# A change to a kernel

A Trainium2 kernel in Tile. Each change is traced through the code before it is run; then its result is given, and at the end why.

## The inputs

From the reference program:

~~~python
D_MODEL = 1024
BATCH = 1
SEQ = 1024
DEPTH = 1
HEAD_DIM = 64
RWKV_HEADS = 16
RWKV_DIM = RWKV_HEADS * HEAD_DIM
DECAY_LORA = 64
AAA_LORA = 64
GATE_LORA = 160
GN_EPS = HEAD_DIM * 1e-5
RWKV_IN = 3 * RWKV_DIM + DECAY_LORA + AAA_LORA + GATE_LORA
DIL_GROUPS = ((128, 1), (512, 4), (2048, 16))
HEADS_PER_GROUP = 4
ATTN_HEADS = 3 * HEADS_PER_GROUP
ATTN_DIM = ATTN_HEADS * HEAD_DIM
ATTN_OUT_DIM = HEADS_PER_GROUP * HEAD_DIM
IN_SPLITS = (RWKV_DIM, RWKV_DIM, RWKV_DIM, DECAY_LORA, AAA_LORA, GATE_LORA,
             ATTN_DIM, ATTN_DIM, ATTN_DIM, D_MODEL, D_MODEL)
N_IN = RWKV_IN + 3 * ATTN_DIM + 2 * D_MODEL
MEM_LEN = 256
XATTN_HEADS = 4
XATTN_HEAD_DIM = D_MODEL // XATTN_HEADS
FFN_DIM = 4 * D_MODEL
NORM_EPS = 1e-6
kernel_name = 'hybrid_rwkv7_dilated_alibi_gated'
_drawn_inputs = setup_inputs
def setup_inputs(seed: int = 0) -> dict:
    key = jax.random.key(seed)
    ks = jax.random.split(key, 32)
    f32 = jnp.float32
    nrm = lambda k, shape, scale: jax.random.normal(k, shape, f32) * scale
    L = DEPTH
    return {
        'x': jax.random.normal(ks[0], (BATCH, SEQ, D_MODEL), f32),
        'mem': jax.random.normal(ks[1], (BATCH, MEM_LEN, D_MODEL), f32),
        'norm_mix_g': 1.0 + nrm(ks[2], (L, D_MODEL), 0.02),
        'w_in': nrm(ks[3], (L, D_MODEL, N_IN), D_MODEL ** -0.5),
        'shift_mu': jax.random.uniform(ks[4], (L, RWKV_IN), f32),
        'w0': jax.random.uniform(ks[5], (L, RWKV_DIM), f32, -5.0, 1.0),
        'w2': nrm(ks[6], (L, DECAY_LORA, RWKV_DIM), 0.1),
        'a0': nrm(ks[7], (L, RWKV_DIM), 0.1),
        'a2': nrm(ks[8], (L, AAA_LORA, RWKV_DIM), 0.1),
        'g2': nrm(ks[9], (L, GATE_LORA, RWKV_DIM), GATE_LORA ** -0.5),
        'k_k': 0.85 + nrm(ks[10], (L, RWKV_DIM), 0.05),
        'k_a': 1.0 + nrm(ks[11], (L, RWKV_DIM), 0.05),
        'r_k': nrm(ks[12], (L, RWKV_HEADS, HEAD_DIM), 0.1),
        'gn_w': 1.0 + nrm(ks[13], (L, RWKV_DIM), 0.02),
        'gn_b': nrm(ks[14], (L, RWKV_DIM), 0.02),
        'p_rwkv': nrm(ks[15], (L, RWKV_DIM, D_MODEL), RWKV_DIM ** -0.5),
        'p_attn': nrm(ks[16], (L, ATTN_OUT_DIM, D_MODEL), ATTN_OUT_DIM ** -0.5),
        'w_out': nrm(ks[17], (L, D_MODEL, D_MODEL), D_MODEL ** -0.5),
        'norm_x_g': 1.0 + nrm(ks[18], (L, D_MODEL), 0.02),
        'norm_mem_g': 1.0 + nrm(ks[19], (L, D_MODEL), 0.02),
        'xa_wq': nrm(ks[20], (L, D_MODEL, D_MODEL), D_MODEL ** -0.5),
        'xa_wkv': nrm(ks[21], (L, D_MODEL, 2 * D_MODEL), D_MODEL ** -0.5),
        'xa_wo': nrm(ks[22], (L, D_MODEL, D_MODEL), D_MODEL ** -0.5),
        'norm_ffn_g': 1.0 + nrm(ks[23], (L, D_MODEL), 0.02),
        'ffn_w1': nrm(ks[24], (L, D_MODEL, FFN_DIM), D_MODEL ** -0.5),
        'ffn_w2': nrm(ks[25], (L, FFN_DIM, D_MODEL), FFN_DIM ** -0.5),
        'norm_final_g': 1.0 + nrm(ks[26], (D_MODEL,), 0.02),
    }
def setup_inputs(seed=0):
    import zlib
    import numpy as np
    out = dict(_drawn_inputs(seed))
    spreads = {}
    factors = {'norm_mix_g': 4.315,
     'w2': 3.72,
     'a0': 4.51,
     'k_k': 28.34,
     'k_a': 3.465,
     'gn_w': 34.568,
     'gn_b': 38.099,
     'norm_x_g': 8.0,
     'norm_mem_g': 8.0,
     'norm_ffn_g': 15.519,
     'norm_final_g': 7.811}
    for name, (base, spread) in spreads.items():
        noise = np.random.default_rng([zlib.crc32(name.encode()), seed]).standard_normal(out[name].shape)
        drawn = base * np.exp(spread * noise) if base else spread * noise
        out[name] = __import__('jax').numpy.asarray(drawn.astype(out[name].dtype))
    for name, factor in factors.items():
        out[name] = (out[name] * factor).astype(out[name].dtype)
    return out
~~~

## The kernel

This version passes the check below. Parts that the changes do not touch are left out, as marked.

~~~python
import math
from contextlib import ExitStack
import concourse.bass as bass
import concourse.tile as tile
from concourse import mybir
from concourse.masks import make_identity
from concourse._compat import with_exitstack
F32 = mybir.dt.float32
F32R = mybir.dt.float32r
AF = mybir.ActivationFunctionType
ALU = mybir.AluOpType
AX = mybir.AxisListType
PSUM = bass.MemoryType.PSUM
DRAM = bass.MemoryType.DRAM
P = 128
D = 1024
S = 1024
H2 = 512
NK = 8
CH = 64
RWKV_IN = 3360
ADIM = 768
# ... lines 23 to 35 left out
def hybrid_layer(ctx, tc, x, mem, norm_mix_g, w_in, shift_mu, w0, w2, a0, a2, g2, k_k, k_a, r_k, gn_w, gn_b,
# ... lines 37 to 42 left out
    def nm(s):
        cnt[0] += 1
        return f"{s}_{cnt[0]}"
    const = ctx.enter_context(tc.tile_pool(name="const", bufs=1, reuse_waits="tile"))
    dram = ctx.enter_context(tc.tile_pool(name="dram", bufs=1, space=DRAM))
    xscr = dram.tile([D, S], F32, name="xscr")
    yscr = dram.tile([D, S], F32, name="yscr")
    gdscr = dram.tile([160, S], F32, name="gdscr")
    yascr = dram.tile([256, S], F32, name="yascr")
    gtscr = dram.tile([2 * D, S], F32, name="gtscr")
    uscr = dram.tile([16 * 7 * P, H2], F32, name="uscr")
    oscr = [[dram.tile([S, 132], F32, name=f"oscr{a}{b}") for b in range(3)] for a in range(2)]
    rings = {}
    mms, wn = [], [0]
    wp = ctx.enter_context(tc.tile_pool(name="wp", bufs=3, reuse_waits="tile"))
    wq, wrp = [], []
    act = ctx.enter_context(tc.tile_pool(name="act", bufs=8, reuse_waits="tile"))
    rings["A"] = rings["B"] = act
# ... lines 61 to 64 left out
    ident = const.tile([P, P], F32, name="ident")
    make_identity(nc, ident)
# ... lines 67 to 81 left out
    def wload(src, nk, m, lo_eng):
        sv = src.rearrange("(k p) c -> p k c", p=P)
        hi, lo = [], []
        for k0 in range(0, nk, 4):
            kn = min(4, nk - k0)
            raw = wrp[-1].tile([P, kn, m], F32, tag="wr", name=nm("wr"))
# ... lines 88 to 90 left out
            h = pool.tile([P, kn, m], F32R, tag="wh", name=nm("wh"))
            nc.scalar.copy(h, raw)
# ... lines 93 to 97 left out
    def mm3(ps, w, acts):
        n = len(acts)
        for k, (h, l, (ah, al)) in enumerate(zip(*w, acts)):
# ... lines 101 to 103 left out
    def mm(ps, lhsT, rhs, start=True, stop=True):
        return nc.tensor.matmul(ps, lhsT, rhs, start=start, stop=stop)
    def split(hi, lo, src, lo_eng=None):
        nc.scalar.copy(hi, src)
# ... lines 108 to 113 left out
    def product(w, acts, evac, m=P, n=H2):
        pa = acc_tile()
        ps = pa[0:m, 0:n]
        for k, (h, l, (ah, al)) in enumerate(zip(*w, acts)):
# ... lines 118 to 124 left out
    def weave(*streams):
        live = [[t0 + (t1 - t0) * 0.5 / n, i, (t1 - t0) / n, g] for i, (g, n, t0, t1) in enumerate(streams)]
# ... lines 127 to 133 left out
    def chain(*gens):
        for g in gens:
            yield from g
    nT = [[act_pair("AB"[h]) for h in range(2)] for k in range(NK)]
    pacc = ctx.enter_context(tc.tile_pool(name="pacc", bufs=2, space=PSUM, reuse_waits="tile"))
# ... lines 139 to 141 left out
        return pacc.tile([P, H2], F32, tag="acc", name=nm("acc"))
    with tc.tile_pool(name="n0", bufs=1, side="right", reuse_waits="tile") as n0, \
            tc.tile_pool(name="n0w", bufs=3, side="right", reuse_waits="tile") as n0w, \
            tc.tile_pool(name="n0r", bufs=2, side="right", reuse_waits="tile") as n0r, \
            tc.tile_pool(name="n0p", bufs=2, space=PSUM, reuse_waits="tile") as n0p:
# ... lines 147 to 153 left out
        for base, src in ((V_GMIX, norm_mix_g[0]), (V_W0, w0[0]), (V_A0, a0[0]), (V_KK, k_k[0]), (V_KA, k_a[0]),
# ... lines 155 to 162 left out
        rsb = n0.tile([P, S], F32, name="rsb")
        def squares(half):
            for j in range(4):
                i = half * 4 + j
                sq = n0w.tile([P, D], F32, tag="sq", name=nm("sq"), bufs=4)
                if j % 2:
                    nc.scalar.activation(sq, xt[i], AF.Square, accum_out=ss[:, i:i + 1])
                else:
                    nc.vector.tensor_tensor_reduce(sq, xt[i], xt[i], scale=1.0, scalar=0.0, op0=ALU.mult, op1=ALU.add,
                                                   accum_out=ss[:, i:i + 1])
        def spread(half):
# ... lines 174 to 176 left out
            for j in range(4):
                i = half * 4 + j
                rb = n0w.tile([P, P], F32, tag="rb", name=nm("rb"), bufs=4)
                nc.vector.tensor_copy(rb, ss[:, i:i + 1].broadcast_to([P, P]))
                mm(pr[:, j * P:(j + 1) * P], rb, ident)
            nc.vector.tensor_copy(rsb[:, half * H2:(half + 1) * H2], pr)
        def tiles(half):
            for d in range(NK):
                pt = n0p.tile([P, H2], F32, tag="t", name=nm("pt"), bufs=4)
                for j in range(4):
                    nc.tensor.transpose(pt[:, j * P:(j + 1) * P], xt[half * 4 + j][:, d * P:(d + 1) * P], ident)
                xs = n0w.tile([P, H2], F32, tag="xs", name=nm("xs"))
                nc.scalar.copy(xs, pt)
                nc.sync.dma_start(xscr[d * P:(d + 1) * P, half * H2:(half + 1) * H2], xs)
                tm = n0w.tile([P, H2], F32, tag="tm", name=nm("tm"))
                nc.vector.scalar_tensor_tensor(tm, pt, vec[:, V_GMIX + d:V_GMIX + d + 1],
                                               rsb[:, half * H2:(half + 1) * H2], op0=ALU.mult, op1=ALU.mult)
                (nc.vector.tensor_copy if d % 2 else nc.scalar.copy)(nT[d][half][0], tm)
# ... lines 195 to 199 left out
        nc.tensor.transpose(pv[:, 0:V_N], vr[0:V_N, :], ident[0:V_N, 0:V_N])
# ... lines 201 to 206 left out
        nc.vector.tensor_scalar(omm, vec[:, 0:26], -1.0, 1.0, op0=ALU.mult, op1=ALU.add)
        nc.vector.tensor_scalar(mul2[:, 1:2], mul2[:, 0:1], -1.0, 1.0, op0=ALU.mult, op1=ALU.add)
        nc.vector.tensor_scalar_mul(vx[:, 0:16], vec[:, V_W0:V_W0 + 16], 0.5)
        nc.vector.tensor_scalar_mul(hka, vec[:, V_KA:V_KA + 8], 0.5)
        nc.vector.tensor_scalar(omhka, vec[:, V_KA:V_KA + 8], -0.5, 1.0, op0=ALU.mult, op1=ALU.add)
# ... lines 212 to 214 left out
    rA = rctx.enter_context(tc.tile_pool(name="rA", bufs=2, side="right", reuse_waits="tile"))
    def att_evac(unit, buf, j, half, ps):
# ... lines 217 to 225 left out
        (nc.vector.tensor_copy if j == 1 else nc.scalar.copy)(o, i)
    def att_buf():
        return rA.tile([P, 4, S], F32, tag="A", name=nm("f"))
    UNITS = [(pp, g) for pp in range(2) for g in (1, 2, 0)]
    with tc.tile_pool(name="ra", bufs=1, side="right", reuse_waits="tile") as ra, \
            tc.tile_pool(name="rb", bufs=2, side="right", reuse_waits="tile") as rb, \
            tc.tile_pool(name="rr", bufs=2, side="right", reuse_waits="tile") as rr, \
            tc.tile_pool(name="r3", bufs=3, side="right", reuse_waits="tile") as r3, \
            tc.tile_pool(name="pms", bufs=3, space=PSUM, reuse_waits="tile") as pms, \
            tc.tile_pool(name="psc", bufs=2, space=PSUM, reuse_waits="tile") as psc, \
            tc.tile_pool(name="py", bufs=1, space=PSUM, reuse_waits="tile") as py:
        wrp.append(rr)
        mskA = ra.tile([P, P], mybir.dt.bfloat16, name="mskA")
        nc.gpsimd.memset(mskA, 1.0)
        for b0 in (0, 64):
            nc.gpsimd.affine_select(mskA[b0:b0 + 64, 0:64], mskA[b0:b0 + 64, 0:64], pattern=[[1, 64]],
                                    compare_op=ALU.is_ge, fill=0.0, base=-1, channel_multiplier=-1)
            nc.gpsimd.affine_select(mskA[b0:b0 + 64, 64:128], mskA[b0:b0 + 64, 64:128], pattern=[[1, 64]],
                                    compare_op=ALU.is_ge, fill=0.0, base=0, channel_multiplier=-1)
# ... lines 245 to 250 stand in the diff
            nc.scalar.activation(dst, ps, AF.Identity, scale=om)
            nc.vector.scalar_tensor_tensor(dst[:, 1:H2], ps[:, 0:H2 - 1], mu, dst[:, 1:H2], op0=ALU.mult, op1=ALU.add)
            if half == 0:
                nc.vector.tensor_scalar_mul(carry, ps[:, H2 - 1:H2], mu)
            else:
                nc.vector.tensor_tensor(dst[:, 0:1], dst[:, 0:1], carry, op=ALU.add)
        def c3(ap):
            return ap.rearrange("p (c t) -> p c t", t=CH)
        def vc(o, p):
            return vec[:, o + p:o + p + 1]
        st = {}
# ... lines 262 to 266 left out
        def low_rank(blk):
            c0, m = ((3072, 128), (3200, 128), (3328, 32))[blk]
            carry = rb.tile([P, 1], F32, tag="carry", name=nm("carry"), bufs=4)
            mu, om = (mul2[:, 0:1], mul2[:, 1:2]) if blk == 2 else (vec[:, 24 + blk:25 + blk], omm[:, 24 + blk:25 + blk])
            def evac(half, ps):
                hs = slice(half * H2, (half + 1) * H2)
                gt = r3.tile([P, H2], F32, tag="gt", name=nm("gt"), bufs=GTB)
                if blk == 2:
                    t = r3.tile([P, H2], F32, tag="sl", name=nm("sl"), bufs=1)
                    nc.scalar.copy(t[0:m, :], ps[m:2 * m, :])
# ... lines 277 to 279 left out
                if blk == 0:
                    nc.scalar.activation(gt[0:64, :], gt[0:64, :], AF.Tanh)
                    nc.scalar.copy(WD[0:64, hs], gt[0:64, :])
                    nc.scalar.copy(AD[64:128, hs], gt[64:128, :])
# ... lines 284 to 287 left out
                else:
                    nc.scalar.activation(gt[0:m, :], gt[0:m, :], AF.Tanh, scale=0.5)
                    nc.gpsimd.tensor_scalar(gt[0:m, :], gt[0:m, :], 0.5, 0.5, op0=ALU.mult, op1=ALU.add)
# ... lines 291 to 294 left out
            elif blk == 1:
                yield from dense(w_in2[:, c0:c0 + m], evac, m)
            else:
                w = []
                for k0 in (0, 4):
                    raw = wrp[-1].tile([P, 4, m], F32, tag="wr", name=nm("wr"))
                    nc.sync.dma_start(raw, w_in2[:, c0:c0 + m].rearrange("(k p) c -> p k c", p=P)[:, k0:k0 + 4, :])
                    h = wp.tile([P, 4, 2 * m], F32R, tag="wh", name=nm("wh"))
                    nc.scalar.copy(h[:, :, 0:m], raw)
# ... lines 304 to 316 left out
        def gate(blk):
            def evac(half, ps):
                gt = r3.tile([P, H2], F32, tag="gt", name=nm("gt"), bufs=GTB)
                nc.scalar.activation(gt, ps, AF.Tanh, scale=0.5)
                nc.gpsimd.tensor_scalar(gt, gt, 0.5, 0.5, op0=ALU.mult, op1=ALU.add)
                nc.sync.dma_start(gtscr[blk * P:(blk + 1) * P, half * H2:(half + 1) * H2], gt)
            yield from dense(w_in2[:, GATE0 + blk * P:GATE0 + (blk + 1) * P], evac)
        def proj(p, cols="rkv"):
            if p not in st:
                st[p] = d = {"rkv": [{}, {}]}
                wa = [(rb if i else wrp[-1]).tile([P, 2, P], dt, tag=("wr", "wa1", "wa2")[i], name=nm("wa"), bufs=1 if i else None)
                      for i, dt in enumerate((F32, F32R, F32R))]
                for j, src in enumerate((w2, a2)):
                    for b0 in (0, 64):
                        nc.sync.dma_start(wa[0][b0:b0 + 64, j, :], src[0, :, p * P:(p + 1) * P])
                nc.scalar.copy(wa[1], wa[0])
                nc.gpsimd.tensor_tensor(wa[2], wa[0], wa[1].bitcast(F32), op=ALU.subtract)
                d["wa"] = wa[1:]
            d = st[p]
            for tg in cols:
                j = "rkv".index(tg)
                carry = rb.tile([P, 1], F32, tag="carry", name=nm("carry"), bufs=4)
                def evac(half, ps):
                    t = rb.tile([P, H2], F32, tag=tg, name=nm(tg), bufs=2)
                    shiftmix(ps, t, half, vec[:, 8 * j + p:8 * j + p + 1], omm[:, 8 * j + p:8 * j + p + 1], carry)
                    d["rkv"][half][tg] = t
                yield from dense(w_in2[:, j * D + p * P:j * D + (p + 1) * P], evac)
        def att_gen(unit, fb):
            fb.append(att_buf())
            buf = fb[0]
            for j in range(3):
                c0 = RWKV_IN + j * ADIM + (unit[1] * 4 + unit[0] * 2) * 64
                yield from dense(w_in2[:, c0:c0 + P], lambda half, ps: att_evac(unit, buf, j, half, ps))
        def block_sum(ps, src):
            hi = r3.tile([P, H2], F32R, tag="sp", name=nm("sp"), bufs=1)
            nc.scalar.copy(hi, src)
            lo = r3.tile([P, H2], F32R, tag="sl", name=nm("sl"), bufs=1)
            nc.vector.tensor_tensor(lo, src, hi.bitcast(F32), op=ALU.subtract)
            mm(ps, bones_r, hi, True, False)
            mm(ps, bones_r, lo, False, True)
        def heads():
            return [slice(64 * h, 64 * h + 64) for h in range(2)]
        def both(fn):
            ps = pms.tile([P, 8, CH], F32, tag="m", name=nm("po"))
            for c in range(8):
                for h, hh in enumerate(heads()):
                    mm(ps[hh, c, :], *fn(c, h, hh))
            return ps
        def prep_a(p, half):
            d = st[p]
            hs = slice(half * H2, (half + 1) * H2)
            r, k, v = [d["rkv"][half].get(x) for x in "rkv"]
            wah, wal = d["wa"]
            d[half] = e = {}
            psw = pms.tile([P, H2], F32, tag="m", name=nm("psw"))
            psa = pms.tile([P, H2], F32, tag="m", name=nm("psa"))
            mm(psw, wah[:, 0, :], WD[:, hs], True, False)
# ... lines 374 to 394 stand in the diff
            yield
            kk = sq
            nc.vector.tensor_scalar_max(kk, pss, 1e-24)
            nc.scalar.activation(kk, kk, AF.Ln, scale=2.0 ** 20)
            nc.scalar.activation(kk, kk, AF.Exp, bias=l2b, scale=-0.5)
            yield
            nc.vector.scalar_tensor_tensor(kk, k, vc(V_KK, p), kk, op0=ALU.mult, op1=ALU.mult)
            nc.vector.scalar_tensor_tensor(sg, ta, 1.0, cs, op0=ALU.add, op1=ALU.mult)
            yield
            nc.gpsimd.tensor_scalar(ta, ta, hka[:, p:p + 1], omhka[:, p:p + 1], op0=ALU.mult, op1=ALU.add)
            nc.vector.tensor_tensor(k, k, ta, op=ALU.mult)
            yield
        def prep_b(p, half):
            d = st[p]
# ... lines 409 to 418 stand in the diff
            yield
            nc.vector.scalar_tensor_tensor(bk[:, :, 0, :], c3(kk), 0.5, c3(sg), op0=ALU.mult, op1=ALU.mult)
            nc.vector.tensor_tensor(bk[:, :, 1, :], c3(k), c3(Gi), op=ALU.mult)
            yield
            nc.vector.tensor_tensor(ar[:, :, 1, :], c3(r), c3(G), op=ALU.mult)
            e["gC"] = gC = rb.tile([P, 8, 1], F32, tag="gC", name=nm("gC"), bufs=4)
            nc.vector.tensor_copy(gC, c3(G)[:, :, CH - 1:CH])
            yield
            if half == 0:
                d["A"] = A = rA.tile([P, 16, 2, P], F32, tag="A", name=nm("A"))
                d["Am"] = A.rearrange("p c h t -> p (c h) t")
            A = d["A"]
            for q in range(2):
                pas = [pms.tile([P, 4, P], F32, tag="m", name=nm("pa")) for _ in range(2)]
                def pa(i, h):
                    return mm(pas[h][:, i, :], bk[64 * h:64 * h + 64, q * 4 + i, :, :],
                              ar[64 * h:64 * h + 64, q * 4 + i, :, :])
                first = pa(0, 1)
                with tc.issue_after(first.ins):
                    pa(0, 0)
                    for i in range(1, 4):
                        for h in range(2):
                            pa(i, h)
                c0 = half * 8 + q * 4
                for h in range(2):
                    nc.vector.tensor_tensor(A[:, c0:c0 + 4, h, :], pas[h],
# ... lines 445 to 451 stand in the diff
            uvp = UV.rearrange("p (q e) f -> p q e f", e=2)
# ... lines 453 to 459 stand in the diff
                    nc.tensor.transpose(pb[:, i, :], bk[:, q * 4 + i, :, :], ident)
                nc.scalar.copy(BK[:, q * 4:q * 4 + 4, :], pb)
                yield
            ps = both(lambda c, h, hh: (d["Am"][64:128, half * 16 + 2 * c + h, 0:64], UV[64:128, c, hh]))
            for hh in heads():
                nc.scalar.copy(UV[0:64, :, hh], ps[hh])
            yield
        def prep_c(p, half):
            d = st[p]
            r, k, v = [d["rkv"][half].get(x) for x in "rkv"]
            nc.vector.scalar_tensor_tensor(r, r, vc(V_RK, p), k, op0=ALU.mult, op1=ALU.mult)
            yield
            psb = pms.tile([P, H2], F32, tag="m", name=nm("psb"))
            block_sum(psb, r)
            yield
            d[half]["bv"] = bv = rb.tile([P, H2], F32, tag="bv", name=nm("bv"), bufs=3)
            nc.vector.tensor_tensor(bv, psb, v, op=ALU.mult)
            nc.gpsimd.tensor_scalar(bv, bv, 1.0, vc(V_GB, p), op0=ALU.mult, op1=ALU.add)
            yield
        def after_scan():
            return tc.issue_after(dve[-1].ins) if dve else ExitStack()
        def solve(p):
            Am = st[p]["Am"]
            L = Am[64:128, :, 0:32]
            tmp = Am[64:128, :, 32:64]
            for b in range(2):
                q0 = 32 * b
                with after_scan():
                    nc.vector.transpose(L[q0:q0 + 32], Am[q0:q0 + 32, :, q0:q0 + 32].rearrange("p m t -> p t m"))
                yield
            for s in range(1, 31):
                n = 31 - s
                tv = tmp[:, 0:n, 0:s]
                with after_scan():
                    nc.vector.tensor_tensor(tv, L[:, s + 1:32, s:s + 1].broadcast_to([64, n, s]),
                                     L[:, s:s + 1, 0:s].broadcast_to([64, n, s]), op=ALU.mult)
                    nc.vector.tensor_tensor(L[:, s + 1:32, 0:s], L[:, s + 1:32, 0:s], tv, op=ALU.add)
                yield
# ... lines 498 to 504 stand in the diff
                q0 = 32 * b
                with after_scan():
                    nc.vector.transpose(Am[q0:q0 + 32, :, q0:q0 + 32].rearrange("p m t -> p t m"), L[q0:q0 + 32])
                yield
            st[p]["XP"] = XP
        def solve_pe(p):
            Am, XP = st[p]["Am"], st[p]["XP"]
            for g in range(2):
                gs = slice(g * 16, g * 16 + 16)
                pp = pms.tile([P, 16, 32], F32, tag="m", name=nm("pp"))
                for e in range(2):
                    with tc.issue_after(mms[-1].ins):
                        for m in range(8 * e, 8 * e + 8):
                            mm(pp[32:64, m, :], Am[0:32, g * 16 + m, 32:64], XP[0:32, g * 16 + m, :])
                    if e:
                        nc.scalar.copy(XP[32:64, gs, :], pp[32:64])
                    yield
            for g in range(2):
                gs = slice(g * 16, g * 16 + 16)
                px = pms.tile([P, 16, 32], F32, tag="m", name=nm("px"))
                for e in range(2):
                    with tc.issue_after(mms[-1].ins):
                        for m in range(8 * e, 8 * e + 8):
                            mm(px[0:32, m, :], XP[32:64, g * 16 + m, :], Am[32:64, g * 16 + m, 32:64])
                    if e:
                        nc.scalar.copy(Am[0:32, gs, 32:64], px[0:32])
                    yield
# ... lines 532 to 543 stand in the diff
            yield
            pu = both(lambda c, h, hh: (Am[0:64, m0 + 2 * c + h, 0:64], UV[0:64, c, hh]))
            for hh in heads():
                nc.scalar.copy(UV[0:64, :, hh], pu[hh])
            yield
            pw = both(lambda c, h, hh: (Am[0:64, m0 + 2 * c + h, 0:64], WT[:, c, hh]))
            Wm = Am[0:64, m0:m0 + 16, 0:64].rearrange("p (c h) t -> p c h t", h=2)
            for h, hh in enumerate(heads()):
# ... lines 552 to 599 stand in the diff
            yield
            nc.vector.scalar_tensor_tensor(y, pm, -1.0 / 64, y, op0=ALU.mult, op1=ALU.add)
            nc.scalar.activation(q, y, AF.Square)
            yield
            pvv = pms.tile([P, H2], F32, tag="m", name=nm("pvv"))
            block_sum(pvv, q)
            yield
            nc.scalar.activation(q, pvv, AF.Ln, bias=eps_g, scale=1.0 / 64)
            nc.scalar.activation(q, q, AF.Exp, scale=-0.5)
            yield
            nc.vector.scalar_tensor_tensor(y, y, vc(V_GW, p), q, op0=ALU.mult, op1=ALU.mult)
# ... lines 611 to 643 stand in the diff
        fbuf = fb[0]
    SLOPES = [2.0 ** (-8.0 * (h + 1) / 12.0) for h in range(12)]
    def hsl(half):
        return slice(half * H2, (half + 1) * H2)
    hp = ctx.enter_context(tc.tile_pool(name="hp", bufs=1, reuse_waits="tile"))
    hT = [[hp.tile([P, H2], F32, name=f"h{d}_{hf}") for hf in range(2)] for d in range(NK)]
    bt = ctx.enter_context(tc.tile_pool(name="bt", bufs=4, reuse_waits="tile"))
    wn[0] = 0
    wrp.append(ctx.enter_context(tc.tile_pool(name="wr", bufs=3, reuse_waits="tile")))
    wq.append(ctx.enter_context(tc.tile_pool(name="wq", bufs=1, reuse_waits="tile")))
    ones = hp.tile([P, P], F32, name="ones")
    nc.gpsimd.memset(ones, 1.0)
    with tc.tile_pool(name="ab", bufs=2, side="right", reuse_waits="tile") as ab, \
            tc.tile_pool(name="yt", bufs=2, side="right", reuse_waits="tile") as ytp, \
            tc.tile_pool(name="aps", bufs=2, space=PSUM, reuse_waits="tile") as aps, \
            tc.tile_pool(name="apt", bufs=2, space=PSUM, reuse_waits="tile") as apt, \
            tc.tile_pool(name="apo", bufs=2, space=PSUM, reuse_waits="tile") as apo:
# ... lines 661 to 666 left out
        def mixture(On, half):
            bs = slice(half * 4, half * 4 + 4)
# ... lines 669 to 677 left out
            for g in range(3):
                nc.vector.tensor_tensor(den[:, g], e[:, g], On[g][:, bs, 130:132], op=ALU.mult)
# ... lines 680 to 682 left out
            for g in range(3):
                nc.vector.tensor_tensor(e[:, g], e[:, g], den[:, 0], op=ALU.mult)
                og = On[g][:, bs, 0:128].rearrange("p b (h d) -> p b h d", h=2)
                nc.vector.tensor_tensor(og, og, e[:, g].unsqueeze(3).broadcast_to([P, 4, 2, 64]), op=ALU.mult)
# ... lines 687 to 689 left out
        def y_attn(O, pp, half):
            pt = apt.tile([P, 4, P], F32, tag="t", name=nm("pty"))
            for q in range(4):
                nc.tensor.transpose(pt[:, q, :], O[:, half * 4 + q, 0:128], ident)
            pt = pt.rearrange("p e t -> p (e t)")
            if pp == 0:
                yc = ab.tile([P, H2], F32, tag="yc", name=nm("yc"), bufs=1)
                nc.scalar.copy(yc, pt)
                nc.sync.dma_start(yascr[0:P, hsl(half)], yc)
            else:
                if half == 0:
                    yb = rA.tile([P, 8, H2], F32R, tag="A", name=nm("yaT"))
# ... lines 702 to 705 left out
        def attend(unit, buf):
# ... lines 707 to 709 left out
            V = buf[:, 3, :].rearrange("p (b f) -> p b f", f=P)
            bias = ab.tile([P, 2, 256], F32, tag="bias", name=nm("bias"), bufs=2)
            for h in range(2):
                nc.gpsimd.tensor_scalar(bias[:, h, :], Tab, -SLOPES[h0 + h] * DILS[g] * 8.0, 0.0,
                                        op0=ALU.mult, op1=ALU.add)
# ... lines 715 to 718 left out
            def turn(q):
                pt = apt.tile([P, 4, P], F32, tag="t", name=nm("ptv"))
                for e in range(4):
                    b = q * 4 + e
                    nc.tensor.transpose(pt[:, e, :], vF[:, b * P:(b + 1) * P], ident)
                nc.scalar.copy(V[:, q * 4:q * 4 + 4, :], pt)
# ... lines 725 to 729 left out
            def scores(b):
                prev = before(b)
                lo = 0 if prev is not None else 128
                sc[b] = sS = ab.tile([P, 2, 256], F32, tag="sS", name=nm("sS"), bufs=2)
                nm2 = ab.tile([P, 2], F32, tag="nm", name=nm("nm"), bufs=4)
                for h in range(2):
                    pS = aps.tile([P, 256], F32, tag="s", name=nm("pS"))
                    hh = slice(64 * h, 64 * h + 64)
                    qb = qF[hh, b * P:(b + 1) * P]
                    if prev == b - 1:
                        mm(pS, qb, kF[hh, prev * P:prev * P + 256])
                    else:
                        if prev is not None:
                            mm(pS[:, 0:128], qb, kF[hh, prev * P:prev * P + P])
                        mm(pS[:, 128:256], qb, kF[hh, b * P:b * P + P])
# ... lines 745 to 751 left out
            def values(b):
                prev, sS = before(b), sc[b]
                kts = (0, 1) if prev is not None else (1,)
                PT = ab.tile([P, 4, P], F32, tag="PT", name=nm("PT"))
                pT = apt.tile([P, 4, P], F32, tag="t", name=nm("pT"))
                for h in range(2):
                    for kt in kts:
                        nc.tensor.transpose(pT[:, h * 2 + kt, :], sS[:, h, kt * P:(kt + 1) * P], ident)
                if prev is not None:
                    (nc.scalar.copy if b % 2 else nc.vector.tensor_copy)(PT, pT)
# ... lines 762 to 765 left out
                for h in range(2):
                    hh = slice(64 * h, 64 * h + 64)
                    for kt in kts:
                        mm(pO[:, hh], PT[:, h * 2 + kt, :], V[:, b if kt else prev, hh], kt == kts[0], kt == 1)
                (nc.vector.tensor_copy if b % 2 else nc.scalar.copy)(Og[:, b, 0:128], pO)
# ... lines 771 to 805 left out
        def y_gate(half, k):
            hs = hsl(half)
            if k == 0:
# ... lines 809 to 814 left out
                for b0 in (0, 32, 64):
                    nc.sync.dma_start(gb[b0:b0 + 32, :], gdscr[128:160, hs])
                nc.scalar.copy(gh[0:96, 1, :], gb[0:96, :])
# ... lines 818 to 820 left out
            kc = slice(k * P, (k + 1) * P)
            gw = [ytp.tile([P, 2, P], dt, tag=f"g2{i}", name=nm("g2")) for i, dt in enumerate((F32, F32R))]
            wl = ytp.tile([P, P], F32R, tag="g2l", name=nm("g2l"))
            nc.sync.dma_start(gw[0][:, 0, :], g2[0, 0:128, kc])
            for b0 in (0, 32, 64):
                nc.sync.dma_start(gw[0][b0:b0 + 32, 1, :], g2[0, 128:160, kc])
            split(gw[1][:, 0, :], wl, gw[0][:, 0, :])
            nc.scalar.copy(gw[1][0:96, 1, :], gw[0][0:96, 1, :])
# ... lines 829 to 834 left out
            mm(pg, gw[1][:, 0, :], gh[:, 0, :], True, False)
            mm(pg, gw[1][:, 0, :], gl, False, False)
            mm(pg, wl, gh[:, 0, :], False, False)
            mm(pg, gw[1][0:96, 1, :], gh[0:96, 1, :], False, True)
            nc.vector.tensor_tensor(yr, pg, yr, op=ALU.mult)
# ... lines 840 to 843 left out
        def rwkv_out(half, d):
            dc = slice(d * P, (d + 1) * P)
            w = wload(p_rwkv[0][:, dc], NK, P, nc.gpsimd)
            gt = bt.tile([P, H2], F32, tag="nt", name=nm("g1"))
            nc.sync.dma_start(gt, gtscr[dc, hsl(half)])
            yield from product(w, yT[half], lambda ps: nc.vector.tensor_tensor(hT[d][half], ps, gt, op=ALU.mult))
        def att_proj(unit, bufs):
            bufs.append(att_buf())
            for j in range(3):
                c0 = RWKV_IN + j * ADIM + (unit[1] * 4 + unit[0] * 2) * 64
                w = wload(w_in2[:, c0:c0 + P], NK, P, nc.gpsimd)
# ... lines 855 to 857 left out
        for ui, unit in enumerate(UNITS):
# ... lines 859 to 862 left out
            else:
# ... lines 864 to 866 left out
                weave((chain(*fill), 96, 0, 100), (attend(unit, fbuf), 31, *A5))
    rings["C"] = ctx.enter_context(tc.tile_pool(name="actC", bufs=8, reuse_waits="tile"))
    pms = ctx.enter_context(tc.tile_pool(name="bpms", bufs=4, space=PSUM, reuse_waits="tile"))
    def ms_tile():
        return pms.tile([P, H2], F32, tag="m", name=nm("ms"))
# ... lines 872 to 876 left out
    def attn_out(half, d):
        dc = slice(d * P, (d + 1) * P)
# ... lines 879 to 881 left out
        def evac(ps):
            nc.vector.tensor_tensor(gt, ps, gt, op=ALU.mult)
# ... lines 884 to 887 left out
        yield from product(w, [yaT[k][half] for k in range(2)], evac)
    attn_load(0)
    attn_load(1)
    xtp = rctx.enter_context(tc.tile_pool(name="xt", bufs=2, side="right", reuse_waits="tile"))
    mts = []
    def mem_load(i):
        pcs = []
        s1 = xtp.tile([P, 4], F32, tag="st", name=nm("ms1"), bufs=4)
        for e in range(2):
            t = xtp.tile([P, H2], F32, tag=("pth", "ptl")[e], name=nm("mt"))
            nc.sync.dma_start(t, mem2[i * P:(i + 1) * P, e * H2:(e + 1) * H2])
            sq = bt.tile([P, H2], F32, tag="nt", name=nm("sq"))
            nc.scalar.activation(sq, t, AF.Square, accum_out=s1[:, e:e + 1])
            pcs.append(t)
        nc.vector.tensor_tensor(s1[:, 0:1], s1[:, 0:1], s1[:, 1:2], op=ALU.add)
        rstd_small(s1[:, 0:1], s1[:, 0:1], eps_n)
        for t in pcs:
            nc.vector.tensor_scalar_mul(t, t, s1[:, 0:1])
        mts.append(pcs)
    for d in range(NK):
        for _ in chain(rwkv_out(1, d), attn_out(0, d)):
# ... lines 909 to 911 left out
    def sq_accum(ssq, h, first):
        if first:
            nc.scalar.activation(ssq, h, AF.Square)
        else:
            sq = bt.tile([P, H2], F32, tag="nt", name=nm("sq"))
            nc.scalar.activation(sq, h, AF.Square)
            nc.vector.tensor_tensor(ssq, ssq, sq, op=ALU.add)
    def rms(ssq, got, ps_tile):
        ps = ps_tile()
        for j in range(4):
            mm(ps[:, j:j + 1], ssq[:, j * P:(j + 1) * P], ones[:, 0:1])
# ... lines 923 to 926 left out
        for j in range(4):
            nc.vector.tensor_scalar_mul(rs[:, j * P:(j + 1) * P], ident, rt[:, j:j + 1])
        yield
        pr = ps_tile()
        for j in range(4):
            mm(pr[:, j * P:(j + 1) * P], ones, rs[:, j * P:(j + 1) * P])
        nc.scalar.copy(rs, pr)
        got.append(rs)
        yield
    def norm_gen(ssq, res, half, gcol, ring):
# ... lines 937 to 939 left out
        for d in range(NK):
            t = bt.tile([P, H2], F32, tag="nt", name=nm("nt"))
            nc.vector.scalar_tensor_tensor(t, hT[d][half], vec[:, gcol + d:gcol + d + 1], rs, op0=ALU.mult,
                                           op1=ALU.mult)
# ... lines 944 to 947 left out
    xps = rctx.enter_context(tc.tile_pool(name="xps", bufs=2, space=PSUM, reuse_waits="tile"))
    kb = rA.tile([P, 8, 2, 256], F32R, tag="A", name=nm("KT"))
# ... lines 950 to 974 left out
        yield from product(w, mact, evac, n=256)
    def mem_v(cb):
        vf = vfs.pop(0)
        pt = ms_tile()
        cs = slice((cb - 8) * P, (cb - 7) * P)
# ... lines 980 to 1007 left out
    vb = rA.tile([P, 2, 2, D], F32R, tag="A", name=nm("VT"))
# ... lines 1009 to 1027 left out
    def xatt(q, half, oh):
# ... lines 1029 to 1039 left out
            st = xtp.tile([P, 4], F32, tag="st", name=nm("st"), bufs=4)
# ... lines 1041 to 1060 left out
        def values(hd, e):
            po = xps.tile([P, H2], F32, tag="o", name=nm("po"))
            cs = slice((hd * 2 + e) * P, (hd * 2 + e + 1) * P)
# ... lines 1064 to 1105 left out
        return fs.tile([P, H2], F32, tag="sg", name=nm("sg"), bufs=7)
# ... lines 1107 to 1117 left out
        h = pool.tile([P, 4, P], F32R, tag="wh", name=nm("wh"))
# ... lines 1119 to 1123 left out
        return wrp[-1].tile([P, 4, P], F32, tag="wr", name=nm("ws"))
    def weights(views, early=False):
        a = [None if early else f_raw(v) for v in views]
        c = {}
        def get(j):
            if j < 2:
                return f_split(f_raw(views[j]) if early else a[j])
            if not c:
                c[3], c[2] = f_sum(), f_sum()
                nc.vector.tensor_tensor(c[3], a[2], a[3], op=ALU.add)
                nc.vector.tensor_tensor(c[2], c[3], a[0], op=ALU.subtract)
            if j in (2, 3):
                return f_split(c[j])
            if j == 4:
                c[4] = f_sum()
                nc.vector.tensor_tensor(c[4], a[0], a[2], op=ALU.subtract)
                w = f_split(c[4])
                c[6] = f_sum()
                nc.vector.tensor_tensor(c[6], a[1], c[2], op=ALU.subtract)
                return w
            return f_split(a[3] if j == 5 else c[6])
# ... lines 1145 to 1157 left out
    def add(dst, a, b, eng=None):
        (eng or nc.vector).tensor_tensor(dst, a, b, op=ALU.add)
    def up_evac(p, st, j):
# ... lines 1161 to 1163 left out
        ps = st["p", j]
# ... lines 1165 to 1203 left out
        elif j == 6:
# ... lines 1205 to 1210 left out
            t1, t2, t4 = [staged() for _ in range(3)]
# ... lines 1212 to 1221 left out
        ps = st["p", j]
# ... lines 1223 to 1314 left out
    b0, made = [[], []], []
# ... lines 1316 to 1325 left out
        return dict(st={}, w=weights(views), evac=evac, **kw)
# ... lines 1327 to 1337 left out
    def finish(d, half):
# ... lines 1339 to 1342 left out
        sq = staged().rearrange("p (j c) -> p j c", j=4)
# ... lines 1344 to 1427 left out
~~~

## The check

Each version is built for the chip and then run in the instruction-level simulator with its race detector on. The run must end, and the outputs must be finite and agree with the reference within bounds. A version can fail by a data race, a semaphore race, a deadlock, NaN or inf, wrong values, a read of memory that it has not written, or a refusal by the build. The simulator fills memory that was never written with NaN and refuses most reads of bytes that still belong to an earlier tile. Tile gives a tile its slot at its first write; tiles of one tag take their slots in the order in which the code first writes them, while other ready work may be reordered; a deadlock over slots is found when the kernel is built.

## Change 1, to the kernel above

~~~diff
--- before.py
+++ after.py
@@ -245,6 +245,8 @@
         smask = ra.tile([P, H2], mybir.dt.uint8, name="smask")
         nc.gpsimd.memset(smask, 1)
         nc.gpsimd.memset(smask.rearrange("p (c t) -> p c t", t=CH)[:, :, 0:1], 0)
+        id2 = ra.tile([P, 1, CH], F32, name="id2")
+        nc.vector.tensor_tensor(id2[:, 0, :], ident[:, 0:CH], ident[:, CH:P], op=ALU.add)
         WD = ra.tile([P, S], F32R, name="WD")
         AD = ra.tile([P, S], F32R, name="AD")
         def shiftmix(ps, dst, half, mu, om, carry):
@@ -374,21 +376,21 @@
             mm(psa, wah[:, 1, :], AD[:, hs], True, False)
             mm(psw, wal[0:64, 0, :], WD[0:64, hs], False, True)
             mm(psa, wal[64:128, 1, :], AD[64:128, hs], False, True)
-            e["sg"] = sg = r3.tile([P, H2], F32, tag="t0", name=nm("sg"), bufs=1)
+            e["sg"] = sg = r3.tile([P, H2], F32, tag="t0", name=nm("sg"), bufs=2)
             nc.scalar.activation(sg, psw, AF.Tanh, bias=hw0[:, p:p + 1], scale=0.5)
-            tt = r3.tile([P, 2, H2], F32, tag="t3", name=nm("ta"), bufs=2)
-            e["ta"], e["kk"] = ta, sq = tt[:, 0, :], tt[:, 1, :]
+            ta = r3.tile([P, H2], F32, tag="ta", name=nm("ta"), bufs=2)
+            e["kk"] = sq = r3.tile([P, H2], F32, tag="kk", name=nm("kk"), bufs=2)
             nc.scalar.activation(ta, psa, AF.Tanh, bias=ha0[:, p:p + 1], scale=0.5)
             yield
             nc.vector.tensor_scalar_add(sg, sg, 1.0)
-            cs = r3.tile([P, H2], F32, tag="t1", name=nm("cs"), bufs=1)
+            cs = r3.tile([P, H2], F32, tag="t1", name=nm("cs"), bufs=2)
             nc.vector.tensor_tensor_scan(cs, smask, sg, 0.0, op0=ALU.mult, op1=ALU.add)
             nc.scalar.activation(sq, k, AF.Square, scale=vc(V_KK, p))
             yield
             pss = pms.tile([P, H2], F32, tag="m", name=nm("pss"))
             block_sum(pss, sq)
             yield
-            e["G"] = G = r3.tile([P, H2], F32, tag="t2", name=nm("G"), bufs=1)
+            e["G"] = G = r3.tile([P, H2], F32, tag="t2", name=nm("G"), bufs=2)
             nc.scalar.activation(G, cs, AF.Exp, scale=-0.5 * CDEC)
             nc.scalar.activation(cs, cs, AF.Exp, scale=0.5 * CDEC)
             e["Gi"] = cs
@@ -409,10 +411,10 @@
             e = d[half]
             r, k, v = [d["rkv"][half].get(x) for x in "rkv"]
             sg, kk, G, Gi = e["sg"], e["kk"], e["G"], e["Gi"]
-            ara = r3.tile([P, 2, 8, CH], F32, tag="ar", name=nm("ar"), bufs=3)
+            ara = r3.tile([P, 2, 8, CH], F32, tag="ar", name=nm("ar"), bufs=2)
             e["ara"], e["ar"] = ara, ara.rearrange("p e c t -> p c e t")
             ar = e["ar"]
-            bk = r3.tile([P, 8, 2, CH], F32, tag="bk", name=nm("bk"), bufs=1)
+            bk = r3.tile([P, 8, 2, CH], F32, tag="bk", name=nm("bk"), bufs=2)
             nc.vector.scalar_tensor_tensor(ar[:, :, 0, 1:CH], c3(kk)[:, :, 1:CH], -1.0, c3(G)[:, :, 0:CH - 1],
                                            op0=ALU.mult, op1=ALU.mult)
             nc.vector.tensor_scalar_mul(ar[:, :, 0, 0:1], c3(kk)[:, :, 0:1], -1.0)
@@ -445,7 +447,7 @@
                                             mskA.unsqueeze(1).broadcast_to([P, 4, P]), op=ALU.mult)
                 yield
             nc.vector.tensor_tensor(bk, bk, gC.unsqueeze(3).broadcast_to([P, 8, 2, CH]), op=ALU.mult)
-            e["UV"] = UV = rb.tile([P, 8, P], F32, tag="UV", name=nm("UV"), bufs=3)
+            e["UV"] = UV = rb.tile([P, 8, P], F32, tag="UV", name=nm("UV"), bufs=2)
             pvt = pms.tile([P, 4, P], F32, tag="m", name=nm("pvt"))
             for q in range(4):
                 nc.tensor.transpose(pvt[:, q, :], v[:, q * P:(q + 1) * P], ident)
@@ -453,7 +455,7 @@
             nc.scalar.copy(uvp[64:128, :, 0, :], pvt[0:64])
             nc.vector.tensor_copy(uvp[64:128, :, 1, :], pvt[64:128])
             yield
-            e["BK"] = BK = rb.tile([P, 8, P], F32, tag="BK", name=nm("BK"), bufs=3)
+            e["BK"] = BK = rb.tile([P, 8, P], F32, tag="BK", name=nm("BK"), bufs=2)
             for q in range(2):
                 pb = pms.tile([P, 4, P], F32, tag="m", name=nm("pb"))
                 for i in range(4):
@@ -498,7 +500,7 @@
             lf = Am.rearrange("p m t -> p (m t)")
             with after_scan():
                 nc.vector.memset(lf[64:128, 0:32 * (P + 1) - P:P + 1], 1.0)
-                XP = r3.tile([64, 32, 32], F32, tag="t3", name=nm("XP"), bufs=2)
+                XP = r3.tile([64, 32, 32], F32, tag="XP", name=nm("XP"), bufs=1)
                 nc.vector.transpose(XP[0:32].rearrange("p m s -> p s m"), L[0:32].rearrange("p t s -> p s t"))
             yield
             for b in range(2):
@@ -532,12 +534,16 @@
         def post(p, half):
             d = st[p]
             Am = d["Am"]
-            ar, UV, BK = [d[half][x] for x in ("ar", "UV", "BK")]
+            ar, UV, BK, gC = [d[half][x] for x in ("ar", "UV", "BK", "gC")]
             m0 = half * 16
+            if half == 0:
+                d["S"] = rA.tile([P, 2, 4, 8, CH], F32, tag="A", name=nm("S"))
+            St = d["S"][:, half]
+            nc.gpsimd.tensor_tensor(St[:, 0], id2.broadcast_to([P, 8, CH]), gC.broadcast_to([P, 8, CH]), op=ALU.mult)
             pt = pms.tile([P, 4, P], F32, tag="m", name=nm("paT"))
             for q in range(4):
                 nc.tensor.transpose(pt[:, q, :], d[half]["ara"][:, 0, 2 * q:2 * q + 2, :], ident)
-            WT = r3.tile([64, 8, P], F32, tag="WT", name=nm("WT"), bufs=1)
+            WT = r3.tile([64, 8, P], F32, tag="bk", name=nm("WT"), bufs=2)
             wtp = WT.rearrange("p (q e) f -> p q e f", e=2)
             nc.scalar.copy(wtp[:, :, 0, :], pt[0:64])
             nc.vector.tensor_copy(wtp[:, :, 1, :], pt[64:128])
@@ -552,48 +558,42 @@
                 (nc.vector.tensor_copy if h else nc.scalar.copy)(Wm[:, :, h, :], pw[hh])
             yield
             ps = both(lambda c, h, hh: (Am[0:64, m0 + 2 * c + h, 0:64], BK[0:64, c, hh]))
-            nc.scalar.copy(ar[:, :, 0, :], ps)
+            nc.vector.tensor_tensor(St[:, 0], St[:, 0], ps, op=ALU.add)
+            yield
+            ps = both(lambda c, h, hh: (BK[:, c, hh], UV[:, c, hh]))
+            nc.scalar.copy(St[:, 2], ps)
             yield
             ps = both(lambda c, h, hh: (Am[0:64, m0 + 2 * c + h, 0:64], Am[0:64, m0 + 2 * c + h, 64:128]))
-            nc.vector.tensor_tensor(ar[:, :, 1, :], ar[:, :, 1, :], ps, op=ALU.add)
+            nc.vector.tensor_tensor(St[:, 1], ar[:, :, 1, :], ps, op=ALU.add)
+            yield
+            ps = both(lambda c, h, hh: (UV[:, c, hh], Am[:, m0 + 2 * c + h, 64:128]))
+            nc.scalar.copy(St[:, 3], ps)
             yield
         def scan(p, half):
             d = st[p]
-            Am = d["Am"]
-            ar, UV, BK, gC = [d[half][x] for x in ("ar", "UV", "BK", "gC")]
-            Z = d.get("Z")
+            St = d["S"][:, half]
             pY = py.tile([P, H2], F32, tag="y", name=nm("pY"))
             d["y", half] = pY
+            if half == 0:
+                d["Z"] = rb.tile([P, CH], F32, tag="Z", name=nm("Z"), bufs=3)
+                nc.gpsimd.memset(d["Z"], 0.0)
             for c in range(8):
-                m0 = half * 16 + c * 2
-                cs = slice(c * CH, (c + 1) * CH)
-                Zn = None
+                Z = d["Z"]
                 if half == 0 or c < 7:
                     pz = psc.tile([P, CH], F32, tag="s", name=nm("pz"))
                     for hh in heads():
-                        mm(pz[hh, :], BK[:, c, hh], UV[:, c, hh], True, Z is None)
-                    if Z is not None:
-                        for hh in heads():
-                            mm(pz[hh, :], ar[hh, c, 0, :], Z[hh, :], False, True)
-                    Zn = rb.tile([P, CH], F32, tag="Z", name=nm("Z"), bufs=4)
-                    if Z is None:
-                        dve.append(nc.vector.tensor_copy(Zn, pz))
-                    else:
-                        dve.append(nc.vector.scalar_tensor_tensor(Zn, Z, gC[:, c, :], pz, op0=ALU.mult, op1=ALU.add))
-                for h, hh in enumerate(heads()):
-                    mm(pY[hh, cs], UV[:, c, hh], Am[:, m0 + h, 64:128], True, Z is None)
-                if Z is not None:
-                    for hh in heads():
-                        mm(pY[hh, cs], Z[hh, :], ar[hh, c, 1, :], False, True)
+                        mm(pz[hh, :], St[hh, 0, c, :], Z[hh, :])
+                    d["Z"] = rb.tile([P, CH], F32, tag="Z", name=nm("Z"), bufs=3)
+                    dve.append(nc.vector.tensor_tensor(d["Z"], pz, St[:, 2, c, :], op=ALU.add))
+                for hh in heads():
+                    mm(pY[hh, c * CH:(c + 1) * CH], Z[hh, :], St[hh, 1, c, :])
                 yield
-                Z = Zn
-            d["Z"] = Z
         def gnorm(p, half):
             pY = st[p]["y", half]
             bv = st[p][half]["bv"]
-            tt = r3.tile([P, 2, H2], F32, tag="t3", name=nm("y"), bufs=2)
-            y, q = tt[:, 0, :], tt[:, 1, :]
-            nc.scalar.copy(y, pY)
+            y = r3.tile([P, H2], F32, tag="y", name=nm("y"), bufs=1)
+            q = r3.tile([P, H2], F32, tag="ta", name=nm("q"), bufs=2)
+            nc.vector.tensor_tensor(y, pY, st[p]["S"][:, half, 3].rearrange("p c t -> p (c t)"), op=ALU.add)
             yield
             pm = pms.tile([P, H2], F32, tag="m", name=nm("pm"))
             block_sum(pm, y)
@@ -611,33 +611,37 @@
             nc.gpsimd.tensor_tensor(y, y, bv, op=ALU.add)
             nc.sync.dma_start(yscr[p * P:(p + 1) * P, half * H2:(half + 1) * H2], y)
             yield
-        W = dict(sp=(0, 10), po=(11, 24), s0=(24, 38), s1=(39, 56), g0=(40, 52), g1=(60, 72),
-                 a0=(0, 12), b0=(13, 27), c0=(27, 32), a1=(14, 28), b1=(36, 50), c1=(43, 48), so=(52, 96))
+        W = dict(sp=(0, 9), po=(8, 25), s0=(28, 42), s1=(43, 60), g0=(45, 57), g1=(62, 74),
+                 b0=(20, 36), c0=(36, 40), b1=(29, 45), c1=(45, 49), so=(46, 96), a0=(62, 78), a1=(76, 94))
+        W0 = dict(b0=(20, 34), c0=(34, 39), b1=(30, 44), c1=(44, 49), so=(45, 90), a0=(68, 82), a1=(80, 96))
         GD = [4, 1, 1, 1, 1, 1, 1, 4, 2]
         gates, fb = iter(range(16)), []
         for _ in chain(low_rank(0), proj(0, "kr")):
             pass
         for p in range(-1, 8):
             sts = []
+            V = W if p >= 0 else W0
             DN = [gate(next(gates)) for _ in range(GD[p + 1])]
             n = len(DN)
             if p < 0:
                 DN = [proj(0, "v"), low_rank(1), low_rank(2)] + DN
                 n += 3
+                sts += [(prep_a(0, 0), 7, 0, 16), (prep_a(0, 1), 7, 14, 30)]
+            cut = 100
             if p < 6:
-                DN.append(proj(p + 2))
-                n += 3
+                cut = 42 if p >= 0 else 50
+                sts.append((proj(p + 2, "krv"), 48, cut, 100))
+                sts += [(prep_a(p + 2, 0), 7, *V["a0"]), (prep_a(p + 2, 1), 7, *V["a1"])]
             if p == 7:
                 DN.append(att_gen(UNITS[0], fb))
                 n += 3
-            sts.append((chain(*DN), 16 * max(n, 1), 0, 100))
+            sts.append((chain(*DN), 16 * max(n, 1), 0, cut))
             if p < 7:
-                sts += [(prep_a(p + 1, 0), 7, *W["a0"]), (prep_b(p + 1, 0), 9, *W["b0"]),
-                        (prep_c(p + 1, 0), 3, *W["c0"]),
-                        (prep_a(p + 1, 1), 7, *W["a1"]), (prep_b(p + 1, 1), 9, *W["b1"]),
-                        (prep_c(p + 1, 1), 3, *W["c1"]), (solve(p + 1), 35, *W["so"])]
+                sts += [(prep_b(p + 1, 0), 9, *V["b0"]), (prep_c(p + 1, 0), 3, *V["c0"]),
+                        (prep_b(p + 1, 1), 9, *V["b1"]), (prep_c(p + 1, 1), 3, *V["c1"]),
+                        (solve(p + 1), 35, *V["so"])]
             if p >= 0:
-                sts += [(solve_pe(p), 8, *W["sp"]), (chain(post(p, 0), post(p, 1)), 10, *W["po"]),
+                sts += [(solve_pe(p), 8, *W["sp"]), (chain(post(p, 0), post(p, 1)), 14, *W["po"]),
                         (scan(p, 0), 8, *W["s0"]), (scan(p, 1), 8, *W["s1"]),
                         (gnorm(p, 0), 6, *W["g0"]), (gnorm(p, 1), 6, *W["g1"])]
             weave(*sts)
~~~

### Trace

1. The diff, in order.
 - `id2` [P,1,64] joins pool `ra`.
 - prep_a: tags `t0`, `t1`, `t2` go from 1 to 2 slots. The paired `t3` tile splits into `ta` (2) and `kk` (2).
 - prep_b: `ar` 3→2, `bk` 1→2, `UV` 3→2, `BK` 3→2.
 - solve: `XP` gets its own tag with 1 slot.
 - post: a new 16 KiB tile `S` takes tag `A` (2 slots), and `WT` moves to tag `bk`. St0..St3 replace the in-place writes to `ar`, and two more products are formed.
 - scan: it reads only `S` and `Z` (3 slots), and Z starts at zero.
 - gnorm: `y` gets its own tag (1), `q` goes on `ta`, and S3 is added.
 - Schedule: new windows, `W0`, prep_a for p+2, and proj(p+2) in a stream of its own.

2. Space. One H2 tile is 2048 B. Before: t0, t1, t2 6 KiB; t3 8; ar 12; bk 4; WT 4; UV 12; BK 12; Z 1; total 59 KiB. After: t0, t1, t2 12; ta 4; kk 4; ar 8; bk 8; XP 4; y 2; UV 8; BK 8; Z 0.75; id2 0.25; total 59 KiB. S is 2·4·8·64·4 = 16384 B and A is 16·2·128·4 = 16384 B, so that slot does not grow. No PSUM pool changes.

3. Algebra of the state update. Previously Zn = gC·Z + BKᵀUV + ar0ᵀZ. Row j of `id2` holds a 1 at column j mod 64, so `id2*gC` is diag(gC) for each head. St0 = diag + ps, and `mm(pz[hh], St[hh,0,c], Z[hh])` gives gC·Z + psᵀZ. St2 is `both(BK, UV)`, the old first product, and it is added by the DVE line. That matches.

4. Algebra of the output. The old value was UVᵀAm[:, m, 64:128] + Zᵀar1. St3 holds the first term and St1 = ar1 + ps. pY = ZᵀSt1, and gnorm adds `S[:, half, 3]`. Does St3 read UV too early? UV[0:64] is rewritten in segment 1 of post and St3 is segment 6. Wm changes only columns 0:64 of Am, while St3 reads 64:128. The result is the same.

5. First trip: Z is written by `nc.gpsimd.memset(d["Z"], 0.0)` before the first mm. At half 0, c=7 a new Z is made and carries into half 1. At half 1, c=7 none is made. Every matmul uses start=True, and in pY each has its own columns within its head's partitions. The Trainium skill's PSUM page says such a start clears status bits and not data, so columns of pY already finished survive.

6. Operand legality. `St[:,0]` on gpsimd has SBUF operands only. DVE reads pz, ps or pY together with one SBUF operand, so there is one PSUM tensor input each. Both `id2` inputs start at partition 0. PSUM reads are fp32. Both heads fill all 128 partitions of `ps` before the whole-tile copies.

7. Tag A order. Steps of a stream fall at t0+(t1−t0)(i+0.5)/n. post has 7 yields per half, 14 in all, over 8..25. S(p) is first written at 8.6, and the last read of Am is at 24.4. A(p+1) is first written in segment 3 of prep_b, at 20+16·3.5/9 = 26.2, after that read. So the sequence is A(0), S(0), A(1) in A(0)'s slot, then S(1) in S(0)'s slot. The last reader of S(p) is gnorm(p,1) at 63, before the next trip. At p=7 two gates take 32 of 80 steps, so att_gen starts near 40 and takes A(7)'s slot, free since 25.

8. solve_pe to post: the last of 8 steps in 0..9 is 8.44, post's first is 8.61. prep_b(p+1,1) last reads Am[64:128, :, 0:64] at 44.1, and solve starts overwriting at 46.7. For W0 the figures are 43.2 and 45.6. Both orders hold.

9. Reduced tags.
 - ara(p+1,0) is written at 20.9, and ara(p,0) is last read at 14.7. For half 1: 29.9 against 23.2.
 - UV(p+1,0) at 29.8 against 15.9. UV(p+1,1) at 38.8 against 24.4. BK comes one segment later still.
 - WT(p,1) dies at 19.5. bk(p+1,0) is first written at 22.7 and bk(p+1,1) at 31.7. Both are read last before 43, and the next WT comes in the next trip.
 - XP is written near the end of solve and read in solve_pe at the start of the next trip. One slot suffices.

10. Can prep_a(p+2) overwrite what prep_b(p+1) needs? kk, sg, Gi and G of p+1 are read by 33.4. prep_a(p+2,0) starts at 63.1. In trip −1, prep_a(0) runs 0..30, prep_b(0) begins at 20.8, and prep_a(1,0) at 69. Tag `ta` at the tightest point: ta(p+2,0) from 63 to 77, q(p,1) from 67 to about 71, ta(p+2,1) at 77.3. Two slots are enough. No printed line reads the dropped `e["ta"]`.

11. Does k exist when prep_a fetches it by `.get`? proj(p+2,"krv") makes 48 steps over 42..100, 1.208 each. Even if k is finished in step 16 it lands at 61.9, before 63.1. In trip −1 it is 67.2 against 69. The yields of `dense` are left out; 48 steps for three columns implies 16 each. For trip −1, proj(0,"v") is the first of 112 steps over 0..50 and done near 7, while prep_b(0,0) fetches v at 20.8.

12. Slots of r, k, v are 2 per tag, one tile per half. proj(p+2) begins at 42.6, and its first evacuation must follow several matmuls, later still. Last reads of p+1 are in prep_c(p+1,1), at 45.7 to 48.3. Should an evacuation be written earlier in the code, it would only wait for its slot, since those reads depend on nothing that it holds. wa(p+1) was last read in the previous trip.

13. pY has one slot. scan(p,1) first writes at 44.1 in the code, while gnorm(p,0) reads the old pY at 46. Is this a cycle? The read needs scan(p,0), S and the free `y` slot, none behind scan(p,1). It is ready work and may go first. The Z and pz chain does not read pY. Z needs a slot freed by pY's matmuls, which only follows that same read.

14. bv has three slots. bv(p+1,1) at 48.3 waits for bv(p,0), freed by gnorm(p,0) at 56. Meanwhile psb holds one of three `m` slots. gnorm's pm and pvv can use the other two, and its `sp` and `sl` come after psb's, which are already consumed. The wait resolves.

15. Edges. `after_scan` ties solve to scan adds already issued, and no scan add reads solve(p+1). `mms[-1]` in solve_pe(p) is a product of the previous trip at the first step and of this trip's gate after that, and neither depends on solve_pe(p). GD sums to 16, matching `range(16)`. W0 has all eight keys used for p=−1.

16. Weighing. Nothing found breaks. The riskiest new access is S in tag `A` beside A, closed by post ending at 24.4 before `d["A"]` is rewritten at 26.2. Residual risk lies in the unseen yield count of `dense` and in the one-slot pY wait. The forecast is that the version passes.

Verdict before the run: it passes the check (chance of passing: 86 in 100).

### Result

The version passed the check. It also gave the right result on a Trainium2 chip.

## Why change 1 passed

A near version deadlocked:

~~~text
DeadlockException: Deadlock detected!
Tile A_351_2112 (needed by I-2123, InstTensorTensor from kernel.py::446) is waiting for a slot of tag 'A' of pool 'rA' (bufs=2); all of that tag's slots are held by A_200_1029, S_331_1877.
Tile pa_355_2146 (needed by I-2149, InstMatmult from kernel.py::105) is waiting for a slot of tag 'm' of pool 'pms' (bufs=3); all of that tag's slots are held by pa_352_2113, pa_353_2114, pa_356_2147.
Tile sp_412_2412 (needed by I-2413, InstTensorCopy from kernel.py::354) is waiting for a slot of tag 'sp' of pool 'r3' (bufs=1); all of that tag's slots are held by sp_382_2292.
[cut]
~~~

From that version to this one:

~~~diff
--- before.py
+++ after.py
@@ -612,6 +612,6 @@
             nc.sync.dma_start(yscr[p * P:(p + 1) * P, half * H2:(half + 1) * H2], y)
             yield
-        W = dict(sp=(0, 9), po=(8, 26), s0=(28, 42), s1=(43, 60), g0=(45, 57), g1=(62, 74),
-                 b0=(18, 32), c0=(32, 37), b1=(27, 41), c1=(41, 46), so=(42, 96), a0=(62, 78), a1=(76, 94))
+        W = dict(sp=(0, 9), po=(8, 25), s0=(28, 42), s1=(43, 60), g0=(45, 57), g1=(62, 74),
+                 b0=(20, 36), c0=(36, 40), b1=(29, 45), c1=(45, 49), so=(46, 96), a0=(62, 78), a1=(76, 94))
         W0 = dict(b0=(20, 34), c0=(34, 39), b1=(30, 44), c1=(44, 49), so=(45, 90), a0=(68, 82), a1=(80, 96))
         GD = [4, 1, 1, 1, 1, 1, 1, 4, 2]
~~~

The tightest place is tag `A` of pool `rA`, with two slots for A(p), S(p) and A(p+1). A(p+1) takes A(p)'s slot, so its first masking write waits until `post` has finished reading `Am`.

In the near version `po=(8, 26)` puts the last of 14 post steps at 25.4. `b0=(18, 32)` puts the fourth prep_b step, which writes A(p+1), at 23.4. The code therefore asked for A(p+1) with two post steps still to come, at 24.1 and 25.4.

The message shows the result. A_351_2112 waits while A_200_1029 and S_331_1877 hold the tag, and all three `m` slots hold `pa` tiles. The masking write empties those tiles, but it needs the `A` slot. The remaining `both` products of `post` read `Am` and need an `m` slot. That last link is likely, since the printed part names no PSUM tile of `post`.

Here `po=(8, 25)` ends at 24.4 and `b0=(20, 36)` reaches the write at 26.2, so every read of the old A stands before the claim. The rule that tiles of one tag are first written in code order is given with the check. The windows come from the code. Several window ends differ at once, so no run isolates one of them.

The trace in hindsight. Step 7 decided it, comparing 24.4 with 26.2. It did not say that waiting `pa` tiles would also fill tag `m`.

Two details are false. Step 10 says q(p,1) lives "from 67 to about 71": the multiply by `q` is in gnorm's sixth step, at 73, still before 77.3. Step 15 says "W0 has all eight keys": it has seven, and all seven are used.

Step 11 guessed the yields of the left-out `dense`. The pass settles for the checker the doubts about that count, the single pY slot, bv and the r/k/v slots.

To carry over. When interleaved streams share a small pool and their windows move, compute for each scarce tag where the old tile's last reader stands against the new tile's first write. Also check whether the waiting writer holds the PSUM slots which that reader needs.
